# A change to a kernel

A Trainium2 kernel in raw Bass. Each change is traced through the code before it is run; then its result is given, and at the end why.

## The inputs

From the reference program:

~~~python
D_MODEL = 1024
BATCH = 1
SEQ = 512
DEPTH = 2
DEC_BATCH = 8
DEC_SEQ = 16
PAST_LEN = 128
CHUNK = 64
GROUP_W = D_MODEL // 4
HEAD_DIM = 64
N_HEADS_G = GROUP_W // HEAD_DIM
POOL_WINDOWS = (2, 4, 8, 16)
POOL_GW = GROUP_W // len(POOL_WINDOWS)
POOL_STATE = max(POOL_WINDOWS) - 1
CONV_W = 3
RWKV_DECAY_RANK = 32
RWKV_A_RANK = 32
RWKV_GATE_RANK = 64
RWKV_IN = 3 * GROUP_W + RWKV_DECAY_RANK + RWKV_A_RANK + RWKV_GATE_RANK
RWKV_SPLITS = (GROUP_W, 2 * GROUP_W, 3 * GROUP_W, 3 * GROUP_W + RWKV_DECAY_RANK,
               3 * GROUP_W + RWKV_DECAY_RANK + RWKV_A_RANK)
POOL_IN = GROUP_W
CONV_IN = 3 * GROUP_W
SB_IN = 3 * GROUP_W
PROJ_IN = POOL_IN + RWKV_IN + CONV_IN + SB_IN
PROJ_SPLITS = (POOL_IN, POOL_IN + RWKV_IN, POOL_IN + RWKV_IN + CONV_IN)
D_FF = 256 * ((8 * D_MODEL // 3 + 255) // 256)
Q_BLOCK = 128
RMS_EPS = 1e-6
GN_EPS = 64e-5
kernel_name = 'hybrid_stream_encoder_step'
_drawn_inputs = setup_inputs
def setup_inputs(seed: int = 0) -> dict:
    key = jax.random.key(seed)
    kk = jax.random.split(key, 32)
    L, D, G, H, N = DEPTH, D_MODEL, GROUP_W, N_HEADS_G, HEAD_DIM
    def nrm(i, shape, s):
        return jax.random.normal(kk[i], shape, jnp.float32) * s
    return {
        'x_prompt': nrm(0, (BATCH, SEQ, D), 1.0),
        'x_sample': nrm(1, (DEC_BATCH, DEC_SEQ, D), 1.0),
        'cache_sb_k': nrm(2, (L, DEC_BATCH, PAST_LEN, H, N), 1.0),
        'cache_sb_v': nrm(3, (L, DEC_BATCH, PAST_LEN, H, N), 1.0),
        'state_wkv': nrm(4, (L, DEC_BATCH, H, N, N), 0.5),
        'state_shift': nrm(5, (L, DEC_BATCH, RWKV_IN), 1.0),
        'state_conv': nrm(6, (L, DEC_BATCH, CONV_W - 1, G), 1.0),
        'state_pool': nrm(7, (L, DEC_BATCH, POOL_STATE, G), 1.0),
        'norm_g': 1.0 + nrm(8, (L, 6, D), 0.05),
        'ffn_w_gate': nrm(9, (L, 2, D, D_FF), D ** -0.5),
        'ffn_w_up': nrm(10, (L, 2, D, D_FF), D ** -0.5),
        'ffn_w_down': nrm(11, (L, 2, D_FF, D), D_FF ** -0.5),
        'w_in': nrm(12, (L, D, PROJ_IN), D ** -0.5),
        'w_out': nrm(13, (L, D, D), D ** -0.5),
        'pool_w': nrm(14, (L, len(POOL_WINDOWS), POOL_GW, POOL_GW), POOL_GW ** -0.5),
        'pool_scale': 1.0 + nrm(15, (L, G), 0.1),
        'rwkv_mu': jax.random.uniform(kk[16], (L, RWKV_IN), jnp.float32),
        'rwkv_w0': jax.random.uniform(kk[17], (L, G), jnp.float32, -6.0, -1.0),
        'rwkv_w2': nrm(18, (L, RWKV_DECAY_RANK, G), 0.1),
        'rwkv_a0': nrm(19, (L, G), 0.1),
        'rwkv_a2': nrm(20, (L, RWKV_A_RANK, G), 0.1),
        'rwkv_g2': nrm(21, (L, RWKV_GATE_RANK, G), RWKV_GATE_RANK ** -0.5),
        'rwkv_k_k': 1.0 + nrm(22, (L, G), 0.1),
        'rwkv_k_a': 1.0 + nrm(23, (L, G), 0.1),
        'rwkv_r_k': nrm(24, (L, H, N), 0.1),
        'rwkv_ln_w': 1.0 + nrm(25, (L, G), 0.05),
        'rwkv_ln_b': nrm(26, (L, G), 0.02),
        'conv_w': nrm(27, (L, CONV_W, G), CONV_W ** -0.5),
    }
def setup_inputs(seed=0):
    import zlib
    import numpy as np
    out = dict(_drawn_inputs(seed))
    spreads = {}
    factors = {'rwkv_ln_w': 3.159, 'rwkv_ln_b': 7.579}
    for name, (base, spread) in spreads.items():
        noise = np.random.default_rng([zlib.crc32(name.encode()), seed]).standard_normal(out[name].shape)
        drawn = base * np.exp(spread * noise) if base else spread * noise
        out[name] = __import__('jax').numpy.asarray(drawn.astype(out[name].dtype))
    for name, factor in factors.items():
        out[name] = (out[name] * factor).astype(out[name].dtype)
    return out
~~~

## The kernel

This version passes the check below. Parts that the changes do not touch are left out, as marked.

~~~python
import math
from contextlib import ExitStack
import concourse.bass as bass
from concourse import mybir
from concourse.alu_op_type import AluOpType as ALU
F32 = mybir.dt.float32
F32R = mybir.dt.float32r
ACT = mybir.ActivationFunctionType
P = 128
DEPTH, D, TP, NSTR, TS, PAST = 2, 1024, 512, 8, 16, 128
T = TP + NSTR * TS
TT = T // P
# ... lines 13 to 15 left out
DC = D // P
# ... lines 17 to 26 left out
SLOTS = 8
# ... lines 28 to 48 left out
KHALF = DC // 2
HI_TURNED, HI_EXTRA = 12, 4
VEC = {}
for _n, _c in (("norm_g", 6 * DC), ("pool_scale", GC), ("mu", RC), ("w0", GC), ("a0", GC), ("k_k", GC),
               ("k_a", GC), ("r_k", GC), ("ln_w", GC), ("ln_b", GC), ("conv_w", CONV_W * GC)):
    VEC[_n] = (sum(c for _, c in VEC.values()), _c)
NV = sum(c for _, c in VEC.values())
CON = {}
for _n, _c in (("ident", P), ("ones", P), ("headones", P), ("see_prompt", P), ("see_sample", P),
# ... lines 58 to 60 left out
    CON[_n] = (sum(c for _, c in CON.values()), _c)
NCON = sum(c for _, c in CON.values())
# ... lines 63 to 106 left out
def rule_slots():
    for p, lanes in enumerate(PAIRS):
# ... lines 109 to 129 left out
STEP_OF = {name: (group, k) for group, names in STEPS.items() for k, name in enumerate(names)}
# ... lines 131 to 133 left out
def build(nc, io):
    es = ExitStack()
    with es:
        sems = {}
        def sem(name):
            name = STEP_OF[name][0] if name in STEP_OF else name
            if name not in sems:
                sems[name] = es.enter_context(nc.semaphore(name))
            return sems[name]
        def sb(name, shape, dt=F32, stack=es):
            return stack.enter_context(nc.sbuf_tensor(name, shape, dt))
        XT = sb("xT", [P, DC, T])
# ... lines 146 to 155 left out
        SCR = sb("scratch", [P, 2, T])
# ... lines 157 to 160 left out
        COLS = sb("token_cols", [P, TT])
        EPSC = sb("eps_cols", [P, 3])
        HCOLS = sb("token_head_cols", [P, TT * NH])
# ... lines 164 to 186 left out
        RULE_ROWS = sb("rule_rows", [P, 2 * TT, G], stack=scope)
# ... lines 188 to 191 left out
        TURNED_RAW = sb("token_sums_raw", [P, 3, KHALF, 2, NHALF], stack=scope)
        XRAW = sb("weight_sums_raw", [P, 3, KHALF, P], stack=scope)
# ... lines 194 to 196 left out
        TS_ = sb("token_sums", [P, 3, KHALF, 2, NHALF], F32R, scope)
        XLO = sb("weight_sums_lo", [P, 3, KHALF, P], F32R, scope)
        XHI = sb("weight_sums_hi", [P, 3, KHALF, P], F32R, scope)
# ... lines 200 to 210 left out
        T4RAW = sb("fourth_sum_raw", [P, KHALF, NHALF], stack=scope)
        scope.close()
        scope = ExitStack()
        IO = sb("token_rows", [P, TT, D], stack=scope)
# ... lines 215 to 250 left out
        VT = sb("v_rows", [P, TT, G], stack=scope)
# ... lines 252 to 275 left out
        PS = es.enter_context(nc.psum_tensor("ps", [P, 8, 512], F32))
# ... lines 277 to 285 left out
        def hidden_high(r):
# ... lines 287 to 292 left out
            return H[:, KHALF + r // 2, r % 2, :]
# ... lines 294 to 299 left out
        FRONT, REAR = slice(0, KHALF), slice(KHALF, DC)
# ... lines 301 to 314 left out
        SGB, HB = SCR[:, 0, :], SCR[:, 1, :]
# ... lines 316 to 324 left out
        TAIL = SCR[:].rearrange("p s t -> p (s t)")
        OUTS = RWP[:].rearrange("p c t -> p (c t)")
        KT = SCR[:].rearrange("p s t -> p (s t)").rearrange("p (i n) -> p i n", i=TT)
# ... lines 328 to 346 left out
        INV_ROWS = XSF[:, 0:TT * G]
        MEANS, SPREADS = [PS[:, 4:6, :], PS[:, 6, 0:GC * P].rearrange("p (g n) -> p g n", g=GC)], [PS[:, 4:6, :], PS[:, 7, 0:GC * P].rearrange("p (g n) -> p g n", g=GC)]
        PARTS = (slice(0, TP), slice(TP, T))
        TMP = [[PS[:, 6, 0:384], PS[:, 1, 0:384]], [PS[:, 6, 0:256], PS[:, 6, 256:512]]]
        POST_SUMS = [PS[:, 4, 0:3], PS[:, 7, 256:258]]
# ... lines 352 to 357 stand in the diff
        PROMPT_OUT = [PS[:, 6 + k, :].rearrange("p (i g n) -> p g i n", i=2, g=GC) for k in range(2)]
        SAMPLE_OUT = PS[:, 3, 0:GC * P].rearrange("p (g n) -> p g n", g=GC)
        def unit(u):
            return UNIT_LIST[u]
        def z_bank(u):
# ... lines 363 to 403 left out
        def _(sp):
# ... lines 405 to 427 left out
            def load_x(i):
                src = io["x_prompt"][0, i * P:(i + 1) * P, :] if i < PT else io["x_sample"].rearrange("b t n -> (b t) n")
                sp.dma_start(IO[:, i, :], src).then_inc(sem(f"x_loaded{i}"), 16)
            sp.dma_start(CONS[:], io["consts"][:, 0:KEPT]).then_inc(sem("consts_loaded"), 16)
# ... lines 432 to 434 left out
            for i in range(3, TT):
                load_x(i)
            load_pair(0, 0, 0, (2, 3))
            for l in range(DEPTH):
# ... lines 439 to 441 left out
                for t, w in enumerate(W_TILES):
# ... lines 443 to 500 left out
            for i in range(TT):
# ... lines 502 to 506 left out
                sp.dma_start(dst, IO[:, i, :]).then_inc(sem("y_stored"), 16)
# ... lines 508 to 510 left out
            sp.wait_ge(sem("y_stored"), TT * 16)
        @block.gpsimd
        def _(pool):
# ... lines 514 to 531 left out
            def low_half(s, part):
                return nc.gpsimd.tensor_tensor(WLO[s][:, part], RAW[s][:, part], WHI[s][:, part].bitcast(F32), ALU.subtract)
# ... lines 534 to 556 left out
            for l in range(DEPTH):
# ... lines 558 to 563 left out
                for p, lanes in enumerate(PAIRS):
                    a, t = lanes[-1]
                    pool.wait_ge(sem("lt_ready"), l * TT + t + 1)
# ... lines 567 to 581 left out
        def _(act):
            A = nc.scalar.activation
            def round_weights(b, n=SLOTS, later=0):
                s, u = b % NSLOT, b // NSLOT
                act.wait_ge(sem(f"raw_loaded{s}"), 16 * (u + 1 + later))
                A(WHI[s][:, 0:n], RAW[s][:, 0:n], ACT.Copy).then_inc(sem(f"hi_ready{s}"), 1)
            def round_down(l, f, q):
                if q < len(DOWN_ORDER):
                    m, b = DOWN_ORDER[q]
                    r0, r1 = DOWN_CUTS[b]
                    round_weights(down_block(l, f, m, b), r1 - r0)
            def after_use(b):
                act.wait_ge(sem(f"block_used{b % NSLOT}"), b // NSLOT + 1)
            def x_high(p, g, k):
                c = DC - 1 - k
                l, s = divmod(p, 3)
                act.wait_ge(sem(f"x_ready{g}"), p * DC + k + 1)
                A(H[:, c, 0, GROUPS[g]], XT[:, c, GROUPS[g]], ACT.Copy, scale=vec(l, "norm_g", 2 * s * DC + c)).then_inc(sem(f"h_hi{g}"), 1)
            def x_square(p, g, k):
                c = DC - 1 - k
                A(SQ[:, k - 1, GROUPS[g]] if k else ACC[:, GROUPS[g]], XT[:, c, GROUPS[g]], ACT.Square).then_inc(sem(f"squares{g}"), 1)
            def late_squares(e, i, g):
# ... lines 604 to 609 left out
                A(SCR[:, 0, GROUPS[g]], (YM if e % 3 == 1 else Y)[:, m, GROUPS[g]], ACT.Square).then_inc(sem(f"late_squares{g}"), 1)
            def last_squares(e, g):
# ... lines 612 to 617 left out
                A(SCR[:, 0, GROUPS[g]], psetg(1, g), ACT.Square).then_inc(sem(f"y7_squares{g}"), 1)
# ... lines 619 to 627 left out
            def cross(p):
                e = p - 1
                if p:
                    late = late_tiles(e)
                    for i in range(len(late)):
                        late_squares(e, i, 0)
                        if i == 0 and p % 3 == 2:
                            round_weights(first_block(p))
# ... lines 636 to 639 left out
                    last_squares(e, 1)
                    last_copy(e)
                    post_root(e, 1)
                    return
                b0 = first_block(p)
# ... lines 645 to 655 stand in the diff
                        for i in range(1, len(late)):
                            late_squares(e, i, 1)
                    if p and k == 4:
                        last_squares(e, 1)
                        last_copy(e)
                    if k in rounds:
                        round_weights(b0 + rounds[k])
# ... lines 663 to 666 left out
                round_weights(b0 + 3)
# ... lines 668 to 682 left out
            def base_second(n, l, f):
                act.wait_ge(sem("up_scaled"), n * FT + 2)
                for c in range(KHALF):
                    end = A(TBANKS[:, c], XT[:, c, LATE], ACT.Copy, scale=vec(l, "norm_g", 4 * f * DC + c))
# ... lines 687 to 725 left out
            def ffn(l, f):
                n, b0, e, i0 = l * 2 + f, ffn_block(l, f), l * 3 + 2 * f, WINO_FROM // 2
                round_weights(b0 + 4)
                silu(n, 0)
                round_weights(b0 + 5)
                base_second(n, l, f)
                silu(n, 1)
                round_weights(b0 + 6)
                token_highs(n)
                round_weights(b0 + 7)
# ... lines 736 to 763 left out
                    if r == 17:
                        round_down(l, f, 2)
                    row_high(n, r)
                for m in range(6):
                    for q in (range(3, 8), (8,))[m] if m < 2 else range(3 * m + 3, 3 * m + 6):
                        round_down(l, f, q)
# ... lines 770 to 776 stand in the diff
                    if name in ("norm_g", "conv_w"):
                        src = src.rearrange("s (c p) -> s c p", p=P).rearrange("s c p -> (s c) p")
                    elif name == "r_k":
                        src = src.rearrange("h n -> (h n)").rearrange("(c p) -> c p", p=P)
                    else:
                        src = src.rearrange("(c p) -> c p", p=P)
                    act.dma_start(VROWS[l][r:r + n, :], src).then_inc(sem(f"vec_loaded{l}"), 16)
            for l in range(DEPTH):
# ... lines 785 to 787 left out
                for t in (4, 5, 6):
                    round_weights(in_block(l) + t)
# ... lines 790 to 793 left out
                for t in range(4, NW):
                    if t < NW - 1:
                        round_weights(in_block(l) + t + 3)
# ... lines 797 to 811 left out
                    if t == KK_AT:
                        act.wait_ge(sem("kk_summed"), nth(l, "kk_summed"))
                        A(SCR[:], psets(2), ACT.Sqrt).then_inc(sem("kk_root"), 1)
# ... lines 815 to 820 left out
                    if t == K_AT:
                        act.wait_ge(sem("k_turned"), nth(l, "k_turned"))
                        A(KT[:].rearrange("p i n -> p (i n)"), PSF[:, 2048:2048 + TT * G], ACT.Copy)
# ... lines 824 to 886 left out
                round_weights(in_block(l) + NW + 2)
                round_weights(out_block(l) + 3)
                def intra(p, k, within):
                    lanes = PAIRS[p]
                    if k < len(lanes):
                        a, t = lanes[k]
                        act.wait_ge(sem("diagonal_read"), l * TT + t + 1)
                        A(TOK[:, t % 4], PS[:, 6:8, 0:G], ACT.Copy).then_inc(sem("rows_ready"), 1)
                        beta, kappa = [PS[:, 4:6, w * G:(w + 1) * G].rearrange("p e (g a n) -> p e g a n", g=GC, a=2) for w in (0, 1)]
                        act.wait_ge(sem("lt_ready"), l * TT + t + 1)
# ... lines 897 to 918 left out
                def chain(t, c, part):
                    n, r = l * (CHUNKS + 1) + t * NCH + c, slice(CH * c, CH * c + CH)
                    if part == 1:
                        act.wait_ge(sem("u_in"), n + 1)
                        A(NU[r, :], PS[r, 0, P:P + G], ACT.Copy, scale=-1.0).then_inc(sem("u_done"), 1)
                    if part == 2:
# ... lines 925 to 927 left out
                for p, k, within, steps in rule_slots():
                    intra(p, k, within)
                    for t, c, part in steps:
                        chain(t, c, part)
# ... lines 932 to 939 left out
                for ts, ready, done in zip(PARTS, ("yr_ready", "sample_yr_ready"), ("yr_hi", "sample_yr_hi")):
                    act.wait_ge(sem(ready), nth(l, ready))
                    A(H[:, 2:4, 0, ts], SCR[:, :, ts], ACT.Copy).then_inc(sem(done), 1)
# ... lines 943 to 947 left out
                for m in range(5):
                    if m:
                        round_weights(out_block(l) + m + 3)
# ... lines 951 to 954 left out
            for i in range(PT):
                act.wait_ge(sem("rows_in"), i + 1)
                for h, b in enumerate(ROW_BANKS[i]):
                    end = A(IO[:, i, h * 512:(h + 1) * 512], PS[:, b, :], ACT.Copy)
                end.then_inc(sem("out_rows"), 1)
        @block.vector
        def _(dve):
# ... lines 962 to 969 left out
            def y_add(g):
                V.tensor_tensor(ACC[:, GROUPS[g]], ACC[:, GROUPS[g]], SCR[:, 0, GROUPS[g]], ALU.add)
# ... lines 972 to 984 left out
            def cross(p):
# ... lines 986 to 1005 left out
                def add_x(g, k, n):
                    c = DC - 1 - k
                    V.scalar_tensor_tensor(out=XT[:, c, GROUPS[g]], in0=TMP[g][n], scalar=vec(l0, "norm_g", (2 * s0 + 1) * DC + c),
                                           in1=XT[:, c, GROUPS[g]], op0=ALU.mult, op1=ALU.add).then_inc(sem(f"x_ready{g}"), 1)
                def x_chunks(g, ks):
# ... lines 1011 to 1017 left out
                    for n, k in enumerate(ks):
                        spread_y(g, k, n)
                    fence()
                    for n, k in enumerate(ks):
                        add_x(g, k, n)
                def h_low(g, k):
                    c = DC - 1 - k
                    dve.wait_ge(sem(f"h_hi{g}"), p * DC + k + 1)
                    V.scalar_tensor_tensor(out=H[:, c, 1, GROUPS[g]], in0=XT[:, c, GROUPS[g]], scalar=vec(l1, "norm_g", 2 * s1 * DC + c),
# ... lines 1027 to 1041 left out
                if p == 3 * DEPTH:
# ... lines 1043 to 1051 left out
                    dve.wait_ge(sem("rows_in"), TT)
                    for h, b in enumerate(ROW_BANKS[PT]):
                        V.tensor_copy(IO[:, PT, h * 512:(h + 1) * 512], PS[:, b, :])
# ... lines 1055 to 1078 left out
            def gate_up(n, b0, j):
                for k, (dst, name) in enumerate(((SGB, "gate_scaled"), (HB, "up_scaled"))):
# ... lines 1081 to 1087 left out
            def token_sums(n, l, f):
                g = [vec(l, "norm_g", 4 * f * DC + c) for c in range(DC)]
                dve.wait_ge(sem("token_base"), n + 1)
                for c in range(KHALF):
                    V.scalar_tensor_tensor(out=TURNED_RAW[:, FIRST, c, 1, :], in0=XT[:, c, EARLY], scalar=g[c], in1=TBANKS[:, c], op0=ALU.mult, op1=ALU.subtract)
                fence().then_inc(sem("token_sums"), 1)
                for c in range(KHALF):
                    V.scalar_tensor_tensor(out=TBANKS[:, c], in0=XT[:, KHALF + c, LATE], scalar=g[KHALF + c], in1=TBANKS[:, c], op0=ALU.mult, op1=ALU.subtract)
                fence()
                for c in range(KHALF):
                    V.scalar_tensor_tensor(out=TURNED_RAW[:, SECOND, c, 1, :], in0=XT[:, c, EARLY], scalar=g[c], in1=TBANKS[:, c], op0=ALU.mult, op1=ALU.add)
                fence().then_inc(sem("token_sums"), 1)
                gated(n, 1)
                for c in range(KHALF):
                    V.scalar_tensor_tensor(out=T4RAW[:, c, :], in0=XT[:, KHALF + c, EARLY], scalar=g[KHALF + c], in1=TURNED_RAW[:, SECOND, c, 1, :], op0=ALU.mult, op1=ALU.subtract)
# ... lines 1103 to 1182 left out
            def ffn(l, f):
# ... lines 1184 to 1205 left out
                up_out(n, i, 1)
                row_lows(n, (4, 5, 6))
                gate_sum(n, i, 1)
                gate_out(n, i, 1)
                row_lows(n, (7, 8))
# ... lines 1211 to 1216 stand in the diff
            fence().then_inc(sem("zeroed"), 1)
# ... lines 1218 to 1237 stand in the diff
                cross(l * 3 + 1)
                def u_evac(t):
                    w, q = W_TILES[t], t if t < 4 else t % 2
                    after_use(in_block(l) + t)
                    src = pset(q)
# ... lines 1243 to 1281 left out
                V.tensor_tensor(SCR[:], KK[:], KK[:], ALU.mult)
# ... lines 1283 to 1313 left out
                V.tensor_scalar(SCR[:], SCR[:], 1e-12, None, ALU.max)
                fence()
                V.reciprocal(SCR[:], SCR[:])
                fence()
                u_evac(10)
                V.tensor_tensor(KK[:], KK[:], SCR[:], ALU.mult)
# ... lines 1320 to 1396 left out
                V.tensor_copy(VT[:].rearrange("p i n -> p (i n)"), PSF[:, 2048:2048 + TT * G])
# ... lines 1398 to 1458 left out
                def intra(p, k, within):
                    lanes = PAIRS[p]
                    if k < len(lanes):
                        a, t = lanes[k]
                        q, slot = l * TT + t, t % 4
# ... lines 1464 to 1479 left out
                    if not update and v == 0:
                        for a, t in lanes:
                            dve.wait_ge(sem("scores_copied"), l * TT + t + 1)
# ... lines 1483 to 1494 left out
                    for a, t in lanes:
# ... lines 1496 to 1501 left out
                        if v + 1 == LEVELS[p]:
                            dve.wait_ge(sem("mv_in"), l * TT + t + 1)
                            V.tensor_copy(mv_rows(t), PS[:, 4 + 2 * a, G:2 * G])
                            fence().then_inc(sem("mv_out"), 1)
                def chain(t, c, part):
                    m, r = t * NCH + c, slice(CH * c, CH * c + CH)
                    if part == 0:
# ... lines 1509 to 1511 left out
                    if part == 2:
# ... lines 1513 to 1520 left out
                for p, k, within, steps in rule_slots():
                    intra(p, k, within)
                    for t, c, part in steps:
                        chain(t, c, part)
# ... lines 1525 to 1531 left out
                def centre(ts, mean):
                    V.scalar_tensor_tensor(out=CSP[:, :, ts], in0=mean, scalar=-1.0 / HD, in1=CSP[:, :, ts], op0=ALU.mult, op1=ALU.add)
                    fence()
                    V.tensor_tensor(SCR[:, :, ts], CSP[:, :, ts], CSP[:, :, ts], ALU.mult)
# ... lines 1536 to 1542 left out
                def normed(ts, spread):
                    V.tensor_tensor(SCR[:, :, ts], spread, CSP[:, :, ts], ALU.mult)
                    fence()
                    V.tensor_tensor(SCR[:, :, ts], SCR[:, :, ts], BV[:, :, ts], ALU.add)
# ... lines 1547 to 1566 left out
                invert(slice(PT * NH, TT * NH)).then_inc(sem("sample_inverse_rows"), 1)
                dve.wait_ge(sem("sample_inverse_spread"), nth(l, "sample_inverse_spread"))
                normed(PARTS[1], SPREADS[1]).then_inc(sem("sample_yr_ready"), 1)
                for ts, done in zip(PARTS, ("yr_hi", "sample_yr_hi")):
                    dve.wait_ge(sem(done), nth(l, done))
                    V.tensor_tensor(H[:, 2:4, 1, ts], SCR[:, :, ts], H[:, 2:4, 0, ts].bitcast(F32), ALU.subtract)
# ... lines 1573 to 1578 left out
        def _(pe):
            MM = nc.tensor.matmul
            def turn(out, in_):
                return nc.tensor.transpose(out, in_, IDENT[0:in_.shape[0], 0:in_.shape[0]])
            def busy(bank, n):
                for _ in range(n):
                    MM(PS[:, bank, 0:2 * P], IDENT, CONS[:, 0:2 * P], start=True, stop=True, skip_group_check=True)
# ... lines 1586 to 1595 left out
            def block_ready(b, later=0):
                pe.wait_ge(sem(f"lo_ready{b % NSLOT}"), b // NSLOT + 1 + later)
            def used(end, b):
                end.then_inc(sem(f"block_used{b % NSLOT}"), 1)
            def token_sums(out, g, bufs):
                for n, src in enumerate(bufs):
                    for k, i in enumerate(GROUP_TILES[g]):
                        end = MM(out[:, k:k + 1], src[:, i * P:(i + 1) * P], ONES[:, 0:1], start=n == 0 and k == 0, stop=n == len(bufs) - 1, skip_group_check=True)
# ... lines 1604 to 1613 left out
            def pre_spread(p, g):
                pe.wait_ge(sem(f"norm_diag{g}"), 2 * p + 1)
                for n, i in enumerate(GROUP_TILES[g]):
                    end = MM(PRE_SPREAD[g][:, n, :], ONES, ACC[:, i * P:(i + 1) * P], start=True, stop=True, skip_group_check=True)
                end.then_inc(sem(f"norm_spread{g}"), 1)
            def cross(p):
                e, b0 = p - 1, first_block(p)
                def part(g, q, k, w, j):
                    c = DC - 1 - k
                    return MM(psetg(q, g), (WHI, WLO)[w][(b0 + q) % NSLOT][:, c, :], H[:, c, j, GROUPS[g]],
                              start=k == 0 and w == 0 and j == 0, stop=k == DC - 1 and j == 1)
                def high_ready(q):
                    pe.wait_ge(sem(f"hi_ready{(b0 + q) % NSLOT}"), (b0 + q) // NSLOT + 1)
                def h_high(g, k):
# ... lines 1628 to 1648 stand in the diff
                high_ready(2)
                for k in range(DC):
                    part(0, 2, k, 0, 0)
                if p:
                    post_spread(e, 1)
                block_ready(b0 + 2)
                for k in range(DC):
                    part(0, 2, k, 1, 0)
                for k in range(DC):
                    h_high(1, k)
                    for q in range(3):
                        part(1, q, k, 0, 0)
                        part(1, q, k, 1, 0)
                for k in range(DC):
                    h_low(0, k)
                    for q in range(3):
                        part(0, q, k, 0, 1)
                pre_sums(p, 0)
                for k in range(DC):
                    h_low(1, k)
                    for q in range(3):
                        end = part(1, q, k, 0, 1)
                        if k == DC - 1:
                            used(end, b0 + q)
                block_ready(b0 + 3)
# ... lines 1674 to 1682 left out
            def whole(q, b, later=0):
                block_ready(b, later)
# ... lines 1685 to 1687 left out
            def half_product(out, hi, lo, mov, first=True, last=True):
                for c in range(KHALF):
                    begin, finish = first and c == 0, last and c == KHALF - 1
                    MM(out, hi[:, c, :], mov[:, c, 0, :], start=begin, stop=False, skip_group_check=True)
                    MM(out, hi[:, c, :], mov[:, c, 1, :], start=False, stop=False, skip_group_check=True)
                    end = MM(out, lo[:, c, :], mov[:, c, 0, :], start=False, stop=finish, skip_group_check=True)
# ... lines 1694 to 1716 left out
            def ffn(l, f):
# ... lines 1718 to 1731 left out
                for m, b in DOWN_ORDER:
# ... lines 1733 to 1737 left out
                    block_ready(blk)
# ... lines 1739 to 1743 left out
                def part(m, b, g):
                    blk, (r0, r1) = down_block(l, f, m, b), DOWN_CUTS[b]
                    for r in range(r0, r1):
                        yield r, product(m % 2, blk % NSLOT, r - r0, hidden_row(r), g, r == 0, r == FT - 1)
                m, last = DC - 2, len(DOWN_CUTS) - 1
                pe.wait_ge(sem("y_copied"), copies_before(e) + m - 1)
                for b in range(last):
                    blk = down_block(l, f, m, b)
                    block_ready(blk)
# ... lines 1753 to 1755 left out
                block_ready(down_block(l, f, m, last))
                for r, end in part(m, last, 0):
# ... lines 1758 to 1760 left out
                for b in range(len(DOWN_CUTS)):
                    block_ready(down_block(l, f, m + 1, b))
                    for r, end in part(m + 1, b, 0):
                        pass
                end.then_inc(sem("first_group"), 1)
                for r, end in part(m, last, 1):
                    if r == FT - 1:
                        used(end, down_block(l, f, m, last))
                    if r == DOWN_CUTS[last][0] + 3:
                        post_sums(e, 0)
                for b, (r0, r1) in enumerate(DOWN_CUTS):
                    for r, end in part(m + 1, b, 1):
                        if r == r1 - 1:
# ... lines 1774 to 1794 stand in the diff
                cross(l * 3 + 1)
                def rank_product(lo, hi):
                    for o in range(GC):
                        for g in (0, 1):
                            end = MM(psetg(2 + o, g), SMALLW[lo:hi, o * P:(o + 1) * P], XS[lo:hi, 6, GROUPS[g]], start=True, stop=True)
# ... lines 1800 to 1807 left out
                for g in range(GC):
                    turn(PS[:, 3, 128 + 120 * g:248 + 120 * g], STIN2[0:120, G + g * P:G + (g + 1) * P])
                for g in range(GC):
                    turn(PS[:, 3, 64 + 16 * g:80 + 16 * g], STIN2[0:16, g * P:(g + 1) * P])
                for c in range(RC):
                    end = turn(PS[:, 3, c * NSTR:(c + 1) * NSTR], STIN[0:NSTR, c * P:(c + 1) * P])
                end.then_inc(sem("state_turned"), 1)
                for t in range(4, NW - 1):
# ... lines 1816 to 1818 left out
                    if t == V_AT:
                        block_ready(in_block(l) + t)
                        for c in range(DC):
                            if c == DC // 2:
                                pe.wait_ge(sem("tails_out"), nth(l, "tails_out"))
                                for i in range(TT):
                                    for g in range(GC):
                                        at = 2048 + (i * GC + g) * P
                                        end = turn(PSF[:, at:at + P], SBQ[:, 4 + g, i * P:(i + 1) * P])
# ... lines 1828 to 1843 left out
                    if t == KK_AT:
# ... lines 1845 to 1847 left out
                        head_sums(SCR, 2).then_inc(sem("kk_summed"), 1)
# ... lines 1849 to 1852 left out
                    if t == TAILS_AT:
                        pe.wait_ge(sem("bonus_out"), nth(l, "bonus_out"))
                        pe.wait_ge(sem("tails_ready"), nth(l, "tails_ready"))
                        for c in range(RC):
                            turn(PSF[0:9, 2048 + c * P:2048 + (c + 1) * P], TAIL[:, c * 9:(c + 1) * 9])
                        for g in range(GC):
                            turn(PS[0:18, 6, g * P:(g + 1) * P], TAIL[:, 64 + 18 * g:82 + 18 * g])
                        for g in range(GC):
                            turn(PS[0:120, 7, g * P:(g + 1) * P], TAIL[:, 128 + 120 * g:248 + 120 * g])
                        for g in range(GC):
                            end = turn(PS[0:15, 7, G + g * P:G + (g + 1) * P], TAIL[:, 368 + 15 * g:383 + 15 * g])
# ... lines 1864 to 1872 left out
                    if t == K_AT:
                        pe.wait_ge(sem("pool_scaled"), nth(l, "pool_scaled"))
                        pe.wait_ge(sem("u_out"), l * NW + K_AT)
                        for i in range(TT):
                            for g in range(GC):
                                at = 2048 + (i * GC + g) * P
                                end = turn(PSF[:, at:at + P], SBQ[:, 2 + g, i * P:(i + 1) * P])
                        end.then_inc(sem("k_turned"), 1)
                def scores(u):
# ... lines 1882 to 1896 left out
                    if i < PT:
                        n = (i + 1) * P
                        for e, pr in pairs:
                            MM(PS[:, z + e, n - P:n], IDENT_R, SEE[0], start=True, stop=False, skip_group_check=True)
                        for e, pr in pairs:
                            end = MM(PS[:, z + e, 0:n], SBQ[pr, g, i * P:(i + 1) * P], SBQ[pr, 2 + g, 0:n], start=False, stop=True, skip_group_check=True)
                    else:
                        pe.wait_ge(sem("past_out"), l * GC + g + 1)
                        for e, pr in pairs:
                            turn(PS[:, z + e, 0:PAST], ZT[:, g, e, :])
                        for e, pr in pairs:
                            MM(PS[:, z + e, PAST:2 * P], IDENT_R, SEE[1], start=True, stop=False, skip_group_check=True)
                        for e, pr in pairs:
                            end = MM(PS[:, z + e, PAST:2 * P], SBQ[pr, g, TP:T], SBQ[pr, 2 + g, TP:T], start=False, stop=True, skip_group_check=True)
# ... lines 1911 to 1920 left out
                def turn_attn(u):
# ... lines 1922 to 1924 left out
                    for e in range(2):
                        if u:
                            pe.wait_ge(sem("attnT_out"), 2 * (l * UNITS + u) + e - 1)
                        for b in range(nb):
                            end = turn(PS[:, 4 + e, b * P:(b + 1) * P], SIG[:, u % 2, e, b * P:(b + 1) * P])
                        end.then_inc(sem("attn_turned"), 1)
                def fill(k):
# ... lines 1932 to 1936 left out
                    for j in range(4):
                        g, b = divmod(k * 4 + j, NSTR)
                        end = turn(PS[:, 6, j * P:(j + 1) * P], KC[:, b, g * P:(g + 1) * P])
                    end.then_inc(sem("fill_turned"), 1)
                def values(u):
# ... lines 1942 to 1951 left out
                    else:
                        if g == 0:
                            pe.wait_ge(sem("vc_loaded"), (l + 1) * 16)
                        for e, pr, hc in pairs:
                            MM(PS[pr, 3, g * P:(g + 1) * P], VT[:, PT, hc], AT[:, u % 2, e, 1, :], start=True, stop=False, skip_group_check=True)
                        for b in range(NSTR):
                            at = g * P + b * TS
                            for e, pr, hc in pairs:
                                end = MM(PS[pr, 3, at:at + TS], VC[:, b, hc], AT[:, u % 2, e, 0, b * TS:(b + 1) * TS], start=False, stop=b == NSTR - 1, skip_group_check=True)
                    end.then_inc(sem("attn_done"), 1)
                t = NW - 1
                block_ready(in_block(l) + t)
# ... lines 1964 to 1974 left out
                for it in range(UNITS + 1):
# ... lines 1976 to 1981 left out
                    if it == UNITS - 2:
                        pe.wait_ge(sem("sig_ready"), (l + 1) * UNITS)
                        for i in range(TT):
                            for g in range(GC):
                                at = (i * GC + g) * P
                                end = turn(PSF[:, at:at + P], XS[:, 4 + g, i * P:(i + 1) * P])
# ... lines 1988 to 2005 left out
                def scores(p, a, t):
                    q = l * TT + t
# ... lines 2008 to 2017 left out
                    for k in range(2):
                        for g in range(GC):
                            at = P if t == PT else t % 2 * P
                            turn(PS[:, 6 + k, g * P:(g + 1) * P], BK[:, k, g, at:at + P])
# ... lines 2022 to 2043 left out
                def state_products():
                    AR = ARS[2]
                    pe.wait_ge(sem("stateT_out"), nth(l, "stateT_out"))
                    for b in range(NSTR):
                        for g in range(GC):
                            for e in range(2):
                                c, at = b // HSTR, b % HSTR * TS
                                out = PS[half(e), 6 + c, 0:2 * P].rearrange("p (w g n) -> p w g n", w=2, g=GC)[:, :, g, at:at + TS]
                                end = MM(out, STC[half(e), b, g, :], AR[half(e), g, :, b * TS:(b + 1) * TS], start=g == 0 and b % HSTR == 0, stop=False, skip_group_check=True)
                    end.then_inc(sem("state_rhs_in"), 1)
                def kappa_values():
                    pe.wait_ge(sem("state_rhs_in"), nth(l, "state_rhs_in"))
                    pe.wait_ge(sem("state_rhs_out"), nth(l, "state_rhs_out"))
                    pe.wait_ge(sem("scores_masked"), (l + 1) * TT)
                    for c in (0, 1):
                        for h, g, e, hc, pr in heads():
                            at = P + g * CH
                            MM(PS[pr, 6 + c, at:at + CH], value_rows(PT)[half(c), hc], KR[half(c), 0, e * GC + g, :], start=False, stop=False, skip_group_check=True)
                def intra(p, k, within):
# ... lines 2063 to 2069 left out
                    if not update:
                        if v == 0:
# ... lines 2072 to 2075 left out
                            pe.wait_ge(sem("scores_copied"), l * TT + lanes[-1][1] + 1)
                            pe.wait_ge(sem("rows_ready"), l * TT + lanes[-1][1] + 1)
# ... lines 2078 to 2090 left out
                    for a, t in lanes:
# ... lines 2092 to 2103 left out
                        if v + 1 == LEVELS[p]:
                            if t == 0:
                                pe.wait_ge(sem("values_out"), nth(l, "values_out"))
                            pe.wait_ge(sem("scores_masked"), l * TT + t + 1)
# ... lines 2108 to 2112 left out
                def chain(t, c, part):
# ... lines 2114 to 2116 left out
                    if part == 0:
# ... lines 2118 to 2126 left out
                        for h, g, e, hc, pr in heads():
                            end = MM(PS[pr, 2 + c, g * CH:(g + 1) * CH], ST[pr, g, :], AR[pr, g, 1, places(p, t, c)], start=g == 0, stop=False, skip_group_check=True)
                        end.then_inc(sem("yr_begun"), 1)
                    if part == 1:
# ... lines 2131 to 2137 left out
                        for h, g, e, hc, pr in heads():
                            MM(PS[pr, 1, P + g * CH:P + (g + 1) * CH], TOK[r, slot, 1, hc], value_rows(t)[r, hc], start=g == 0, stop=False, skip_group_check=True)
                        pe.wait_ge(sem("yr_begun"), l * CHUNKS + m + 1)
                        for h, g, e, hc, pr in heads():
                            MM(PS[pr, 2 + c, g * CH:(g + 1) * CH], value_rows(t)[r, hc], KR[r, slot, e * GC + g, :], start=False, stop=False, skip_group_check=True)
                    if part == 2:
                        pe.wait_ge(sem("u_done"), n + 1)
                        for h, g, e, hc, pr in heads():
                            end = MM(PS[pr, 1, P + g * CH:P + (g + 1) * CH], TOK[r, slot, 0, hc], NU[r, hc], start=False, stop=True, skip_group_check=True)
                        end.then_inc(sem("state_in"), 1)
                        for h, g, e, hc, pr in heads():
                            end = MM(PS[pr, 2 + c, g * CH:(g + 1) * CH], NU[r, hc], LR[r, slot, e * GC + g, :], start=False, stop=True, skip_group_check=True)
                        end.then_inc(sem("yr_in"), 1)
                for p, k, within, steps in rule_slots():
                    intra(p, k, within)
                    for t, c, part in steps:
                        chain(t, c, part)
# ... lines 2155 to 2159 left out
                for g in range(GC):
                    end = turn(PS[:, 0, g * P:(g + 1) * P], TOK[:, 1, 0, g * P:(g + 1) * P])
                end.then_inc(sem("rhs_in"), 1)
                pe.wait_ge(sem("yr_out"), l * (CHUNKS + 1) + CHUNKS)
                pe.wait_ge(sem("mv_out"), (l + 1) * TT)
# ... lines 2165 to 2174 left out
                for c in (0, 1):
                    for h, g, e, hc, pr in heads():
                        at = P + g * CH
                        end = MM(PS[pr, 6 + c, at:at + CH], NU[half(c), hc], LR[half(c), 0, e * GC + g, :], start=False, stop=True, skip_group_check=True)
                end.then_inc(sem("yr_in"), 1)
                pe.wait_ge(sem("lo_split"), l + 1)
                block_ready(b0)
# ... lines 2182 to 2184 left out
                for i in range(PT):
                    for g in range(GC):
                        at = i * NH + g * 2
                        end = MM(PS[:, 7, at:at + 2], SCR[:, g, i * P:(i + 1) * P], HEADS[:, 0:P:HD], start=True, stop=True)
# ... lines 2189 to 2194 left out
                for w, spread_rows in enumerate((NMU, NMK)):
                    for h, g, e, hc, pr in heads():
                        for c in (0, 1):
                            end = MM(PS[pr, 2 + c, g * G:(g + 1) * G], TOK[half(c), 0, w, hc], spread_rows[half(c), h].rearrange("p s n -> p (s n)"),
                                     start=w == 0 and g == 0, stop=w == 1, skip_group_check=True)
                end.then_inc(sem("sample_delta"), 1)
                pe.wait_ge(sem("inverse_rows"), nth(l, "inverse_rows"))
                for g in range(GC):
                    for i in range(PT):
                        end = turn(PS[:, 4 + g, i * P:(i + 1) * P], INV_ROWS[:, i * G + g * P:i * G + (g + 1) * P])
# ... lines 2205 to 2207 left out
                for g in range(GC):
                    at = G + g * 2
                    end = MM(PS[:, 6, at:at + 2], SCR[:, g, TP:T], HEADS[:, 0:P:HD], start=True, stop=True)
# ... lines 2211 to 2213 left out
                block_ready(b0 + 1)
                out_chunks(1, others[:2])
                pe.wait_ge(sem("sample_inverse_rows"), nth(l, "sample_inverse_rows"))
                for g in range(GC):
                    end = turn(PS[:, 7, g * P:(g + 1) * P], INV_ROWS[:, PT * G + g * P:PT * G + (g + 1) * P])
# ... lines 2219 to 2261 left out
            for i in range(GT):
                for k in range(DC):
                    c = DC - 1 - k
                    pe.wait_ge(sem("x_ready0"), 3 * DEPTH * DC + k + 1)
# ... lines 2266 to 2309 left out
~~~

## The check

Each version is built for the chip and then run in the instruction-level simulator with its race detector on. The run must end, and the outputs must be finite and agree with the reference within bounds. A version can fail by a data race, a semaphore race, a deadlock, NaN or inf, wrong values, a read of memory that it has not written, or a refusal by the build. The simulator fills memory that was never written with NaN and refuses most reads of bytes that still belong to an earlier tile. The race detector takes semaphore waits and drains, with what follows from them, as order. Queue order serves between TensorE's matmuls and transposes, except in the row-tile case below; on another engine it does not order a compute instruction's write after an earlier compute instruction's read, whatever the distance. It also counts as data races, when nothing orders them, two engines on one PSUM bank and 32-partition quadrant, reads included; two matmuls from different row tiles of one tiling mode into one bank and quadrant; and two Pool instructions in which different Q7 cores both read or both write the same 16 partitions, the cores being counted from each operand's start partition. A wait on an engine's compute instruction covers its earlier compute instructions. Most reads of SBUF or PSUM bytes last written under another tensor's name are refused, padding included.

## Change 1, to the kernel above

~~~diff
--- before.py
+++ after.py
@@ -352,6 +352,7 @@
         POST_SPREAD = [PS[:, 5, 0:384], PS[:, 7, 0:256]]
         PRE_SUMS = [PS[:, 0, 0:3], PS[:, 5, 256:258]]
         PRE_SPREAD = [PS[:, 0:5:2, 0:P], PS[:, 5, 256:512].rearrange("p (i n) -> p i n", i=2)]
+        X_HALVES = (1, 0)
         X_BANKS = ((0, 1), (2, 3), (4, 5), (1, 7), (3, 5))
         ROW_BANKS = ((0, 2), (3, 4), (1, 6), (0, 2), (3, 4))
         GCOLS = [COLS[:, 0:3], COLS[:, 3:5]]
@@ -645,11 +646,10 @@
                 if p % 3 != 2:
                     round_weights(b0)
                 if p == 0:
-                    round_weights(b0 + 1)
                     act.wait_ge(sem("vec_ready"), 1)
                 if p == 3:
                     act.wait_ge(sem("vec_ready"), 2)
-                rounds = {2: 1, 5: 2} if p else {1: 2}
+                rounds = {2: 1, 5: 2} if p else {1: 1, 7: 2}
                 for k in range(DC):
                     x_high(p, 0, k)
                     if p and k == 1:
@@ -770,7 +770,7 @@
                     y_square(e, m)
                 for q in range(21, 24):
                     round_down(l, f, q)
-            act.wait_ge(sem("zeroed"), 1)
+            act.wait_ge(sem("zeroed"), 2)
             for l in range(DEPTH):
                 for name, (r, n) in VEC.items():
                     src = io["norm_g" if name == "norm_g" else ("rwkv_" + name if name not in ("pool_scale", "conv_w") else name)][l]
@@ -1211,6 +1211,8 @@
                 pair_gated(n, i, 1)
                 row_lows(n, range(9, FT))
                 y_tiles(l * 3 + 2 * f)
+            V.memset(SCR[:, 0, 0:P], 0.0)
+            fence().then_inc(sem("zeroed"), 1)
             V.memset(EPSC[:, 0:1], EPS)
             V.memset(EPSC[:, 1:2], 4 * EPS)
             V.memset(EPSC[:, 2:3], GN_EPS)
@@ -1218,20 +1220,22 @@
             def vecs_out(l):
                 dve.wait_ge(sem("vec_turned"), l + 1)
                 V.tensor_copy(LVS[l][:], PS[:, 6, l * P:l * P + NV])
-                fence()
+                fence().then_inc(sem("vec_ready"), 1)
+            def one_minus(l):
                 V.tensor_scalar(KA1S[l][:], LVS[l][:, VEC["k_a"][0]:VEC["k_a"][0] + GC], -1.0, 1.0, ALU.mult, ALU.add)
-                fence().then_inc(sem("vec_ready"), 1)
             for i in range(TT):
-                if i == 3:
+                if i == 2:
                     vecs_out(0)
-                dve.wait_ge(sem("x_turned"), i + 1)
-                for h, b in enumerate(X_BANKS[i]):
-                    V.tensor_copy(XT[:, h * 4:h * 4 + 4, i * P:(i + 1) * P], PS[:, b, :].rearrange("p (c n) -> p c n", n=P))
+                for n, h in enumerate(X_HALVES):
+                    dve.wait_ge(sem("x_turned"), 2 * i + n + 1)
+                    V.tensor_copy(XT[:, h * 4:h * 4 + 4, i * P:(i + 1) * P], PS[:, X_BANKS[i][h], :].rearrange("p (c n) -> p c n", n=P))
+                    if i == 2 or i == TT - 1:
+                        fence().then_inc(sem(f"x_ready{i // 3}"), KHALF)
                 fence().then_inc(sem("x_placed"), 1)
-                if i == 2:
-                    fence().then_inc(sem("x_ready0"), DC)
-            fence().then_inc(sem("x_ready1"), DC)
             vecs_out(1)
+            one_minus(0)
+            one_minus(1)
+            fence()
             for l in range(DEPTH):
                 cross(l * 3)
                 ffn(l, 0)
@@ -1628,21 +1632,41 @@
                     pe.wait_ge(sem(f"h_hi{g}"), p * DC + k + 1)
                 def h_low(g, k):
                     pe.wait_ge(sem(f"h_ready{g}"), p * DC + k + 1)
-                block_ready(b0)
-                for k in range(5):
-                    h_high(0, k)
-                    part(0, 0, k, 0, 0)
-                    part(0, 0, k, 1, 0)
-                high_ready(1)
-                for k in range(5):
-                    part(0, 1, k, 0, 0)
-                for k in range(5, DC):
-                    h_high(0, k)
-                    part(0, 0, k, 0, 0)
-                    part(0, 0, k, 1, 0)
-                    part(0, 1, k, 0, 0)
                 if p:
+                    block_ready(b0)
+                    for k in range(5):
+                        h_high(0, k)
+                        part(0, 0, k, 0, 0)
+                        part(0, 0, k, 1, 0)
+                    high_ready(1)
+                    for k in range(5):
+                        part(0, 1, k, 0, 0)
+                    for k in range(5, DC):
+                        h_high(0, k)
+                        part(0, 0, k, 0, 0)
+                        part(0, 0, k, 1, 0)
+                        part(0, 1, k, 0, 0)
                     post_sums(e, 1)
+                else:
+                    high_ready(0)
+                    for k in range(KHALF):
+                        h_high(0, k)
+                        part(0, 0, k, 0, 0)
+                    high_ready(1)
+                    for k in range(KHALF):
+                        part(0, 1, k, 0, 0)
+                    x_tile(3)
+                    for k in range(KHALF, DC):
+                        h_high(0, k)
+                        part(0, 0, k, 0, 0)
+                        part(0, 1, k, 0, 0)
+                    block_ready(b0)
+                    for k in range(KHALF):
+                        part(0, 0, k, 1, 0)
+                    x_tile(4)
+                    vecs_turned(1)
+                    for k in range(KHALF, DC):
+                        part(0, 0, k, 1, 0)
                 block_ready(b0 + 1)
                 for k in range(DC):
                     part(0, 1, k, 1, 0)
@@ -1774,21 +1798,28 @@
                             used(end, down_block(l, f, m + 1, b))
                         if r == 2:
                             post_spread(e, 0)
-            pe.wait_ge(sem("consts_loaded"), 16)
             def vecs_turned(l):
                 pe.wait_ge(sem(f"vec_loaded{l}"), len(VEC) * 16)
                 turn(PS[:, 6, l * P:l * P + NV], VROWS[l][:]).then_inc(sem("vec_turned"), 1)
-            for i in range(TT):
+            def unread(n):
+                for _ in range(n):
+                    MM(PS[:, 7, 0:P], SCR[:, 0, 0:P], SCR[:, 0, 0:P], start=True, stop=True, skip_group_check=True)
+            def x_tile(i):
                 pe.wait_ge(sem(f"x_loaded{i}"), 16)
                 if i >= 3:
                     pe.wait_ge(sem("x_placed"), (1, 3)[i - 3])
-                for c in range(DC):
-                    end = turn(PS[:, X_BANKS[i][c // 4], c % 4 * P:(c % 4 + 1) * P], IO[:, i, c * P:(c + 1) * P])
-                end.then_inc(sem("x_turned"), 1)
-                if i == 2:
-                    vecs_turned(0)
-            pe.wait_ge(sem("vec_ready"), 1)
-            vecs_turned(1)
+                for h in X_HALVES:
+                    for c in range(4 * h, 4 * h + 4):
+                        end = turn(PS[:, X_BANKS[i][h], c % 4 * P:(c % 4 + 1) * P], IO[:, i, c * P:(c + 1) * P])
+                    end.then_inc(sem("x_turned"), 1)
+            pe.wait_ge(sem("zeroed"), 1)
+            unread(8)
+            pe.wait_ge(sem("consts_loaded"), 16)
+            x_tile(0)
+            unread(3)
+            x_tile(1)
+            vecs_turned(0)
+            x_tile(2)
             for l in range(DEPTH):
                 cross(l * 3)
                 ffn(l, 0)
~~~

### Trace

1. Hunks in order.
- `X_HALVES = (1, 0)` is a new Python tuple.
- ACT `cross(0)`: the early rounding of `b0 + 1` goes, and `rounds` for p = 0 becomes `{1: 1, 7: 2}`.
- ACT start: `zeroed` is awaited at 2.
- DVE start: a memset of `SCR[:, 0, 0:P]` and a second `zeroed` increment.
- DVE placing loop: `vecs_out(0)` stays before tile 2's copies but now at `i == 2`; `x_turned` counts halves; `x_ready0` and `x_ready1` rise by KHALF twice; `vec_ready` comes before KA1S, which moves to `one_minus`.
- PE `cross`: p = 0 gets its own branch, with `x_tile(3)`, `x_tile(4)` and `vecs_turned(1)` inside.
- PE start: `unread` writes bank 7; `x_tile(0..2)` and `vecs_turned(0)` follow; the `vec_ready` wait goes.

2. `zeroed`: DVE does the memset, then `fence().then_inc(sem("zeroed"), 1)`, and later the older fence gives the second increment. PE waits for 1, so SCR columns 0 to 127 are written before `unread(8)` reads them under the name `scratch`. ACT waits for 2, so the older preparation is covered. One engine makes both increments, in order. Operands are fp32 SBUF [128,128] into 128 columns of bank 7, which is legal.

3. Does anything collide with `unread` in bank 7? The next write there is `x_tile(3)`, h = 1, also TensorE. DVE reads bank 7 after x_turned 7. Later SCR writers follow DVE's waits on x_turned, which come after the unread matmuls on PE. Closed.

4. Half counting. Tile i adds two to `x_turned`; DVE waits for 2i + n + 1: 1, 2 for tile 0, 5, 6 for tile 2, 9, 10 for tile 4. h = 1 is copied first, so chunks 4 to 7 arrive first. `x_high` takes c = DC-1-k, so k = 0..3 are chunks 7..4. For group 0, after tile 2's h = 1 the value is 4, after h = 0 it is 8. The XT data each wait needs is therefore present. No printed line outside these hunks waits on `x_turned`; left-out lines might, and nothing is assumed of them.

5. Bank 6. `vecs_turned(0)` writes columns from 0 and `vecs_turned(1)` columns from 128. The wait `pe.wait_ge(sem("vec_ready"), 1)` that kept PE away from DVE's read is gone. Before `vecs_turned(1)` stands `x_tile(4)`, which waits for `x_placed` 3. DVE reaches 3 after tile 2, and `vecs_out(0)` with its fence comes before tile 2's copies. So that wait carries the order.

6. Deadlock? PE issues `x_tile(0)`, `x_tile(1)`, `vecs_turned(0)`, `x_tile(2)` without needing DVE. DVE places tiles 0 and 1, takes vec_turned 1, gives vec_ready 1, places tile 2. ACT, past vec_ready 1, does `x_high` 0 and 1, rounds b0 + 1, continues to k = 7, rounds b0 + 2. PE needs h_hi0 at 4, hi_ready of b0 and b0 + 1, then x_placed 1, h_hi0 at 8, lo_ready of b0, x_placed 3. None needs tile 3 or 4 to be placed. Group 1's `x_high` calls stand in left-out lines. For p > 0 `last_squares(e, 1)` is issued at k == 4 in the same loop, so group 1's x_high for every k cannot sit inside it from k = 0; a loop behind is the plausible form. No cycle in the printed lines.

7. KA1S: `one_minus(0)` reads LVS[0] after the fence in `vecs_out(0)`, and `one_minus(1)` after that in `vecs_out(1)`; a fence follows. A consumer that relied on vec_ready alone is not visible. `part(0, 0, ...)` and `part(0, 1, ...)` in the new branch still issue k = 0, w = 0, j = 0 first, so `start` comes first.

8. Which banks do the products use? The definition of `psetg` is left out. `PRE_SPREAD` takes banks 0, 2, 4 columns 0 to 127, and bank 5 columns 256 to 511; `pset(q)` serves q up to 3 over 640 columns. That fits group 0 in bank 2q from column 128 and group 1 in bank 2q + 1 columns 0 to 255. So group 0 of q = 0, 1, 2 is banks 0, 2, 4, and group 1 is banks 1, 3, 5. `X_BANKS` puts tiles 3 and 4 in 1, 7, 3, 5, the banks group 0 leaves free.

9. Group 0 with the split signal. At x_ready0 = 4, tile 2's h = 0 may still be read by DVE from bank 4. PE writes bank 0 and bank 2 in that stretch, whose tiles 0 and 1 are placed. Bank 4 is first written by `part(0, 2, 0, 0, 0)`, after `h_high(0, 7)`, hence x_ready0 = 8. Covered.

10. `x_tile(3)`: bank 1 held tile 0's h = 1, placed at x_placed 1. `x_tile(4)`: bank 5 held tile 2's h = 1 and bank 3 tile 1's, both placed at x_placed 3. Covered.

11. Group 1: is the same care taken? Tile 4 has `X_BANKS[4]` = (3, 5): h = 1 in bank 5, h = 0 in bank 3. DVE copies bank 5, fences, raises x_ready1 by 4, then waits for x_turned 10 and copies bank 3. ACT's `x_high(0, 1, 0)` needs only x_ready1 >= 1, which the first 4 meets; h_hi1 becomes 1. PE runs `h_high(1, 0)`, then q = 0, 1, 2: `part(1, 1, 0, 0, 0)` writes `psetg(1, 1)`, bank 3 by step 8. DVE's bank 3 copy is ordered before the second increment of x_ready1 only, which is needed first at k = 4.

12. Is there another order? Between `x_tile(4)` and this write PE waits on vec_loaded1, lo_ready of b0 + 1 and b0 + 2, and hi_ready of b0 + 2; these come from DMA, Pool and ACT rounding, none after tile 4's copy as printed. `post_spread` is only for p. `h_low(0, k)`, which would wait on DVE's cross after the loop, comes after the group 1 block. Nothing holds the write. The old code gave x_ready1 its full DC after both halves. The Trainium skill's PSUM page says two engines on one bank and quadrant at the same time collide, and here columns 0 to 255 also overlap outright. In real time many matmuls come between, so values may well be right; the detector asks for order.

13. Weighing: steps 2 to 10 close on printed lines, apart from left-out waiters. Step 11 leaves PE's write of bank 3 unordered with DVE's read of tile 4's second half. Its one soft point is the inferred `psetg`, though the neighbouring constants agree with it. The forecast is a data race, a PSUM one, in `cross(0)`.

Verdict before the run: it fails with a data race (chance of passing: 20 in 100).

### Result

The version failed with a data race.

~~~text
PsumBankConflict: PSUM bank conflict (core 0): PE WRITE(ps) and the earlier DVE READ(ps) both use PSUM bank 3, partitions 0-31, and nothing orders them: the earlier instruction is DVE instruction #15 and engine PE is only synchronized with DVE instructions through #14.
Prior Instruction I-3988 : DVE TensorCopy wait:S[x_turned]>=10 out=[dt.float32@xT_set+512:[[5120, 128], [640, 4], [1, 128]]] in=[dt.float32@ps_set+1536:[[4096, 128], [1, 512]]] 
Current Instruction I-7470 :  PE Matmult out=[dt.float32@ps_set+1536:[[4096, 128], [1, 256]]] in=[dt.float32r@h_split_set+9344:[[10240, 128], [1, 256]], dt.float32r@w_hi1_set+896:[[1024, 128], [1, 128]]] start_tensor_calc=True stop_tensor_calc=False tile_size=(128, 128) tile_position=(0, 0) 
~~~

## Trying a fix

Step 11 found it: DVE instruction #15, the copy after `x_turned` 10, reads tile 4's half h = 0 from bank 3, while PE's columns 0 to 255 write is `part(1, 1, 0, 0, 0)`, synchronized only through #14. PE needs `x_placed` at `TT` first.

~~~diff
--- before.py
+++ after.py
@@ -1679,4 +1679,6 @@
                 for k in range(DC):
                     part(0, 2, k, 1, 0)
+                if not p:
+                    pe.wait_ge(sem("x_placed"), TT)
                 for k in range(DC):
                     h_high(1, k)
~~~

`x_placed` reaches `TT` at the fence after both copies of tile 4, so the new wait orders PE's group 1 writes after every placing read. It cannot block: DVE needs only `x_turned` 10, and `x_tile(4)` is issued earlier. ACT keeps its early start on the first half. The remaining risk is a fault hidden behind this one, such as a left-out waiter on `zeroed` or a reader of KA1S. Chance of passing: 84 in 100.

The patched version passed the check.

The pass confirms that ordering PE's group 1 behind both tile 4 copies clears the race; no chip ran the patched version. The patch cures it, giving up PE's group 1 start on the first half; a wait just before `part(1, 1, 0, 0, 0)` would free q = 0's first products. "DVE needs only `x_turned` 10" leaves out a wait: DVE's loop also waits for `vec_turned` 1, which `vecs_turned(0)` raises before `x_tile(2)`.

## Why change 1 failed

The deciding rule, in the check and on the Trainium skill's PSUM page, is that two engines on one bank and quadrant need an order. Before the change, `fence().then_inc(sem("x_ready1"), DC)` after the placing loop gave it to every group 1 write.

A chip has no order here either. An overlap raises `PSUM_COLLISION` and can corrupt the read, and an earlier write would destroy x columns not yet copied. Whether the timing meets on a chip was not run.

The trace in hindsight. Step 11 decided it, with the very pair the message prints; step 12 rightly found no other wait holding PE back.

Two clauses are false. Step 1: "`vecs_out(0)` stays before tile 2's copies". The old code called it at `i == 3`, so it moved from before tile 3's copies to before tile 2's. Step 5's argument uses the new place correctly and stands. Step 6: "without needing DVE". PE first waits for `zeroed` 1, and `vecs_turned(0)` waits for DMAs that ACT issues only after `zeroed` 2, both raised by DVE; in the printed lines DVE raises them before any wait on PE, so no cycle follows.

Step 8 inferred `psetg` from neighbouring constants; the message's output confirms it for q = 1, group 1. Step 6 guessed where group 1's `x_high` calls stand in left-out lines, and step 7 left open an unseen KA1S consumer. The patched version keeps those lines, so neither fails the check.

To carry over. When a ready count is split into partial increments, take the lowest value that lets a consumer start and check all the bytes and PSUM banks its chain then writes, as well as the data it reads. Here group 0's chain first wrote the bank still being read only after the full count, while group 1's wrote it at the first chunk.
